# A change to a kernel

A Trainium2 kernel in raw Bass. Each change is traced through the code before it is run; then its result is given, and at the end why.

## The inputs

From the reference program:

~~~python
D_MODEL = 1024
BATCH = 1
SEQ = 512
DEPTH = 2
EPS = 1e-6
D_FF = 2816
RET_HEADS = 4
RET_DK = 128
RET_DV = 256
RET_QK = RET_HEADS * RET_DK
RET_V = RET_HEADS * RET_DV
RET_CHUNK = 128
ROPE_BASE = 10000.0
DIL_CONFIGS = ((128, 1), (512, 4), (2048, 16))
DIL_HEADS_PER_GROUP = 4
DIL_HEADS = DIL_HEADS_PER_GROUP * len(DIL_CONFIGS)
DIL_DH = 128
DIL_WIDTH = DIL_HEADS * DIL_DH
DIL_OUT = DIL_HEADS_PER_GROUP * DIL_DH
N_BUCKETS = 32
MAX_DISTANCE = 1024
NEG = -1e30
IN_SIZES = (RET_QK, RET_QK, RET_V, RET_V, DIL_WIDTH, DIL_WIDTH, DIL_WIDTH, D_MODEL, D_MODEL)
IN_WIDTH = sum(IN_SIZES)
IN_SPLITS = tuple(int(s) for s in np.cumsum(IN_SIZES)[:-1])
kernel_name = "hybrid_retention_dilated_macaron_encoder"
_drawn_inputs = setup_inputs
def setup_inputs(seed: int = 0) -> dict:
    key = jax.random.key(seed)
    ks = jax.random.split(key, 24)
    f32 = jnp.float32
    nrm = lambda k, shape, fan_in: jax.random.normal(k, shape, f32) * (fan_in ** -0.5)
    gain = lambda k, shape: 1.0 + 0.02 * jax.random.normal(k, shape, f32)
    decay_exp = (5.0 + jnp.arange(RET_HEADS, dtype=f32))[None, None, :] + \
        0.25 * jax.random.uniform(ks[9], (DEPTH, 2, RET_HEADS), f32)
    return {
        "x": jax.random.normal(ks[0], (BATCH, SEQ, D_MODEL), f32),
        "rel_bias": 0.2 * jax.random.normal(ks[1], (N_BUCKETS, DIL_HEADS), f32),
        "norm_ffn1": gain(ks[2], (DEPTH, D_MODEL)),
        "ffn1_gate": nrm(ks[3], (DEPTH, D_MODEL, D_FF), D_MODEL),
        "ffn1_up": nrm(ks[4], (DEPTH, D_MODEL, D_FF), D_MODEL),
        "ffn1_down": nrm(ks[5], (DEPTH, D_FF, D_MODEL), D_FF),
        "norm_mix": gain(ks[6], (DEPTH, D_MODEL)),
        "w_in": nrm(ks[7], (DEPTH, D_MODEL, IN_WIDTH), D_MODEL),
        "b_gate": 0.02 * jax.random.normal(ks[8], (DEPTH, 2 * D_MODEL), f32),
        "ret_decay_exp": decay_exp,
        "ret_norm": gain(ks[10], (DEPTH, RET_V)),
        "w_ret_o": nrm(ks[11], (DEPTH, RET_V, D_MODEL), RET_V),
        "dil_q_norm": gain(ks[12], (DEPTH, DIL_DH)),
        "dil_k_norm": gain(ks[13], (DEPTH, DIL_DH)),
        "w_dil_o": nrm(ks[14], (DEPTH, DIL_OUT, D_MODEL), DIL_OUT),
        "w_out": nrm(ks[15], (DEPTH, D_MODEL, D_MODEL), D_MODEL),
        "norm_ffn2": gain(ks[16], (DEPTH, D_MODEL)),
        "ffn2_gate": nrm(ks[17], (DEPTH, D_MODEL, D_FF), D_MODEL),
        "ffn2_up": nrm(ks[18], (DEPTH, D_MODEL, D_FF), D_MODEL),
        "ffn2_down": nrm(ks[19], (DEPTH, D_FF, D_MODEL), D_FF),
    }
def setup_inputs(seed=0):
    import zlib
    import numpy as np
    out = dict(_drawn_inputs(seed))
    spreads = {}
    factors = {'rel_bias': 3.463,
     'norm_ffn1': 3.932,
     'norm_mix': 2.862,
     'b_gate': 8.0,
     'ret_norm': 6.281,
     'dil_q_norm': 8.0,
     'dil_k_norm': 8.0,
     'norm_ffn2': 5.128}
    for name, (base, spread) in spreads.items():
        noise = np.random.default_rng([zlib.crc32(name.encode()), seed]).standard_normal(out[name].shape)
        drawn = base * np.exp(spread * noise) if base else spread * noise
        out[name] = __import__('jax').numpy.asarray(drawn.astype(out[name].dtype))
    for name, factor in factors.items():
        out[name] = (out[name] * factor).astype(out[name].dtype)
    return out
~~~

## The kernel

This version passes the check below. Parts that the changes do not touch are left out, as marked.

~~~python
import math
from typing import NamedTuple
import numpy as np
import concourse.bass as bass
from concourse import mybir
from contextlib import ExitStack
P = 128
SEQ, D_MODEL, DEPTH, D_FF = 512, 1024, 2, 2816
RET_HEADS, RET_DK, RET_DV = 4, 128, 256
DIL_GROUPS, DIL_HPG, DIL_DH = 3, 4, 128
N_BUCKETS, MAX_DISTANCE, EPS, NEG = 32, 1024, 1e-6, -1e30
KT = D_MODEL // P
NB = SEQ // P
C_RQ, C_RK, C_RV, C_RG = 0, 512, 1024, 2048
# ... lines 15 to 30 stand in the diff
NG, GT = 8, SEQ // 8
BIASES, DECAYS = 4 * P, NC * P
# ... lines 33 to 50 left out
FIRST_CREDIT = 9
FREE = 1
LO_CREDIT = 2
# ... lines 54 to 61 left out
TURNS = ((2, 1), (0, 0), (1, 3), (3, 2), (4, 1), (5, 0))
# ... lines 63 to 68 left out
def ffn_item(layer, f):
    return layer * ITEMS_LAYER + f * (FFN_ITEMS + MIX_UNITS)
def ffn_tile(layer, f):
    return layer * TILES_LAYER + f * (FFN_TILES + sum(MIX_TILES))
def build(nc, x, rel_bias, rows_t, ffn1_gate, ffn1_up, ffn1_down, w_in,
# ... lines 74 to 77 left out
    ds = bass.ds
# ... lines 79 to 88 left out
    down_v = [w.rearrange(rows, p=P) for w in (ffn1_down, ffn2_down)]
    ctx = ExitStack()
    with ctx:
        def sb(name, shape, dt=fp32):
            return ctx.enter_context(nc.sbuf_tensor(name, shape, dt))
        def sem(name):
            return ctx.enter_context(nc.semaphore(name))
        raw = sb("raw", [P, 3, 2048])
# ... lines 97 to 102 left out
        y_hi = sb("y_hi", [P, 12, SEQ], f32r)
        y_lo = sb("y_lo", [P, 12, SEQ], f32r)
# ... lines 105 to 142 left out
        PB = [ctx.enter_context(nc.psum_tensor(f"proj{i}", [P, SEQ], fp32)) for i in range(4)]
        AB = [ctx.enter_context(nc.psum_tensor(f"acc{i}", [P, SEQ], fp32)) for i in range(4)]
# ... lines 145 to 162 left out
        b11, b21, b12, b22 = (raw[:, which, k:k + PIECE] for which in (0, 1) for k in (0, PIECE))
        t1_sum = cos_sin[:, :, :].rearrange("p t n -> p (t n)")
        t4_sum, t2_sum = (flat[:, t * SEQ:(t + 2) * SEQ] for t in (10, 12))
        piece_src = (b11, t1_sum, b12, t2_sum, b21, t4_sum, b22)
# ... lines 167 to 173 stand in the diff
            return y[:, 2 * half:2 * half + 2, e * TOK:(e + 1) * TOK]
        n_sq, ssq = work[:, 0:8, :], work[:, 12, :]
# ... lines 176 to 199 left out
        first_hi, first_lo = sem("first_hi"), sem("first_lo")
        bias_mm, bias_evicted = sem("bias_mm"), sem("bias_evicted")
        bias_first = sem("bias_first")
        dstep, d_exp, d_log, decay_done = sem("dstep"), sem("d_exp"), sem("d_log"), sem("decay_done")
        bias_out, decay_out, bias_exp, decay_exp = (sem(k) for k in ("bias_out", "decay_out", "bias_exp", "decay_exp"))
        raw_landed = [sem("raw_landed0"), sem("raw_landed1")]
        qkv_landed = [sem(f"qkv_landed{i}") for i in range(6)]
        ffn_landed = [[sem(f"ffn_landed{which}{half}") for half in (0, 1)] for which in (0, 1)]
        down_landed = sem("down_landed")
        weights_hi, weights_lo, tiles_done = sem("weights_hi"), sem("weights_lo"), sem("tiles_done")
        gq_ready, h_hi_ready, h_lo_ready = sem("gq_ready"), sem("h_hi_ready"), sem("h_lo_ready")
        x_squared, ssq_added, norm_sum, norm_var = (sem(k) for k in ("x_squared", "ssq_added", "norm_sum", "norm_var"))
        norm_newton, norm_bcast = sem("norm_newton"), sem("norm_bcast")
        r_ready, rope_tables, r6_ready = sem("r_ready"), sem("rope_tables"), sem("r6_ready")
        gate_scaled, sig_ready, gated_ready, up_scaled = (sem(k) for k in ("gate_scaled", "sig_ready", "gated_ready", "up_scaled"))
        xn_ready, s_ready, op_hi_ready, op_lo_ready, t_ready, edge_ready = (
            sem(k) for k in ("xn_ready", "s_ready", "op_hi_ready", "op_lo_ready", "t_ready", "edge_ready"))
        c1_copied, u2_done, u3_done, c12_done, c21_done, c22_done = (
            sem(k) for k in ("c1_copied", "u2_done", "u3_done", "c12_done", "c21_done", "c22_done"))
        sig_lo_ready, sig_hi_ready, silu_lo_ready, silu_hi_ready = (
            sem(k) for k in ("sig_lo_ready", "sig_hi_ready", "silu_lo_ready", "silu_hi_ready"))
        hidden_ready, hid_hi, hid_lo, ffn_x = (sem(k) for k in ("hidden_ready", "hid_hi", "hid_lo", "ffn_x"))
# ... lines 222 to 245 left out
        def _(sp):
# ... lines 247 to 262 left out
            def qkv_cols(u, layer, n, i):
# ... lines 264 to 267 left out
                for col, blocks, step in TOKEN_COLS[t]:
                    sp.dma_start(v[:, :, :, at:at + blocks * P],
                                 win_v[:, ds(layer, 1), k0:k1, ds(col + n * step, blocks * P)]).then_inc(qkv_landed[i], 16)
                    at += blocks * P
            def gate_up(l, f, which, half, q):
                place = raw[:, which:which + 1, half * PIECE:(half + 1) * PIECE].rearrange("p o (k c) -> p o k c", c=GRP)
                w = (gate_v, up_v)[which][f]
                sp.dma_start(place, w[:, ds(l, 1), 4 * half:4 * half + 4, q * GRP:(q + 1) * GRP]).then_inc(ffn_landed[which][half], 16)
            def down_rows(l, f, q, place=raw[:, 2, :]):
                place = place.rearrange("p (o k c) -> p o k c", o=1, c=D_MODEL)
                for t in (0, 1):
                    sp.dma_start(place[:, :, t:t + 1, :], down_v[f][:, ds(l, 1), 2 * q + t:2 * q + t + 1, :]).then_inc(down_landed, 16)
            def ffn(l, f):
                def after(item):
                    sp.wait_ge(weights_lo, ffn_item(l, f) + item + 1 + LO_CREDIT)
                def whole(which, q):
                    gate_up(l, f, which, 0, q)
                    gate_up(l, f, which, 1, q)
# ... lines 286 to 296 left out
                if not (l or f):
                    sp.wait_ge(bias_out, 16 * 5)
                    down_rows(l, f, 0)
                after(2)
                whole(0, 2)
                after(3)
# ... lines 303 to 319 stand in the diff
                        if q + g + 1 == GROUPS:
                            break
                        for piece, which, half in ((1, 0, 0), (2, 1, 0), (5, 0, 1), (6, 1, 1)):
                            after(I + PROD * g + piece)
                            gate_up(l, f, which, half, q + g + 1)
# ... lines 325 to 399 left out
        def _(pool):
# ... lines 401 to 427 left out
            def weight_edges(l, f):
                F4, I0 = 2 * l + f, ffn_item(l, f) + LO_CREDIT + PAIR_ITEM
                def edges(n, item):
# ... lines 431 to 433 left out
                    if n:
                        pool.wait_ge(weights_lo, item + 2)
                        pool.wait_ge(t_ready, 2 * (FAST * F4 + n - 1) + 1)
                    pool.tensor_tensor(t1_sum, b12, b11, ALU.subtract).then_inc(edge_ready, 1)
# ... lines 438 to 449 stand in the diff
                    pool.wait_ge(ret_o_read, 4 * (4 * l + n) + 2)
                    pool.tensor_tensor(ret_sq[0], ret_sq[0], ret_sq[1], ALU.add).then_inc(ret_sq_added, 1)
                    pool.wait_ge(ret_sq_added, 4 * l + n + 1)
                    pool.wait_ge(ret_pv, 4 * (4 * l + n) + 4)
                    hi, lo = pt_split(y_hi_flat, n, 0), pt_split(y_lo_flat, n, 0)
# ... lines 455 to 461 left out
        def _(pe):
# ... lines 463 to 504 left out
            def ffn(l, f):
                F4, N, I0 = 2 * l + f, 3 * l + 2 * f, ffn_item(l, f)
                c0, g0 = PLAIN * F4, GROUPS * F4
                def split_done(item):
                    pe.wait_ge(weights_lo, I0 + item + 1 + LO_CREDIT)
                def two_pieces(slot):
                    return ring_hi[:, slot * PIECE:(slot + 2) * PIECE], ring_lo[:, slot * PIECE:(slot + 2) * PIECE]
                def gate(item, slot, q, first=False):
# ... lines 513 to 521 left out
                def up(slot, q, t, between={}):
                    pe.wait_ge(up_scaled, 2 * (c0 + q) + t + 1)
                    tile_of(*two_pieces(slot), PB[2 + t], t, between=between)
                def down_part(slot, half, m, bank, start, stop):
                    hi, lo = two_pieces(slot)
                    for t in (0, 1):
                        c = t * D_MODEL + m * P
                        last = three(bank[:, :], hi[:, c:c + P], lo[:, c:c + P], y_hi[:, 2 * half + t, :], y_lo[:, 2 * half + t, :],
                                     start and t == 0, stop and t == 1)
# ... lines 531 to 555 stand in the diff
                    pe.wait_ge(hid_lo, 2 * (g0 + q) + 2)
                    pe.wait_ge(ffn_x, 8 * (DOWNS * F4 + e) + 8)
                    for m in range(4):
                        first(m)
# ... lines 560 to 571 left out
                def product(item, slot, bank, op, adds):
                    split_done(item)
                    for t in (0, 1):
                        for k in range(4):
                            c = slot * PIECE + k * GRP + t * P
                            last = three(bank[:, t * TOK:(t + 1) * TOK], ring_hi[:, c:c + P], ring_lo[:, c:c + P],
# ... lines 578 to 595 stand in the diff
                if N == 0:
                    pe.wait_ge(bias_first, 1)
                up(2, 0, 0, between={5 if N == 0 else 3: [lambda: norm_sums(N)]})
# ... lines 599 to 603 left out
                up(0, 1, 0)
                up(0, 1, 1)
                split_done(4)
                pe.wait_ge(hid_lo, 2 * g0 + 2)
# ... lines 608 to 620 stand in the diff
                if i == 0:
                    pe.wait_ge(qk_ready, 6 * H + 6)
                elif i >= 2:
                    pe.wait_ge(dil_biased, BIASED[4] * H + BIASED[i - 1] + FREE)
                bank, t = AB[i % 2], slice(i * P, (i + 1) * P)
# ... lines 626 to 791 left out
                def gate(u, M, t, at=None, width=2 * P, between={}):
                    pe.wait_ge(mg_scaled, 2 * M + t + 1)
                    tile_cols(u, PB[t], t if at is None else at, width=width, between=between)
# ... lines 795 to 805 left out
                def gates(u, M):
                    begin(u)
                    gate(u, M, 0)
                    gate(u, M, 1)
# ... lines 810 to 895 left out
        def _(act):
# ... lines 897 to 905 left out
            def done(tile):
                act.wait_ge(tiles_done, tile + 1 + FIRST_CREDIT)
# ... lines 908 to 920 left out
            def first_split(l, f):
                act.wait_ge(ffn_landed[0][1], 16 * (GROUPS * (2 * l + f) + 1))
                act.wait_ge(ffn_landed[0][0], 16 * (GROUPS * (2 * l + f) + 1))
                act.wait_ge(tiles_done, ffn_tile(l, f) - 8 + FIRST_CREDIT)
                act.activation(ring_hi[:, 0:2048], raw[:, 0, :], ACT.Copy).then_inc(weights_hi, 1)
            def ffn(l, f):
                F4, N, T0 = 2 * l + f, 3 * l + 2 * f, ffn_tile(l, f)
                c0, g0 = PLAIN * F4, GROUPS * F4
                def free(tiles):
                    act.wait_ge(tiles_done, T0 + tiles + FIRST_CREDIT)
                def hi(slot, words, source):
                    act.activation(ring_hi[:, slot * PIECE:slot * PIECE + words], source, ACT.Copy).then_inc(weights_hi, 1)
                def whole(which, q, slot, tiles):
                    act.wait_ge(ffn_landed[which][0], 16 * (g0 + q + 1))
                    act.wait_ge(ffn_landed[which][1], 16 * (g0 + q + 1))
                    free(tiles)
                    hi(slot, 2048, raw[:, which, :])
                def down_hi(q, slot, tiles, source=raw[:, 2, :]):
                    act.wait_ge(down_landed, 32 * (g0 + q + 1))
                    free(tiles)
                    hi(slot, 2048, source)
                def sigmoids(q):
                    for t in (0, 1):
                        act.wait_ge(gate_scaled, 2 * (c0 + q) + t + 1 + 2)
                        act.activation(sig[:, t, :], gate_s[:, t, :], ACT.Sigmoid).then_inc(sig_ready, 1)
                def hidden_his(q):
                    half = (q + 1) % 2
                    for t in (0, 1):
                        act.wait_ge(hidden_ready, 2 * (g0 + q) + t + 1)
                        act.activation(y_hi[:, 2 * half + t, :], hidden[:, t, :], ACT.Copy).then_inc(hid_hi, 1)
# ... lines 951 to 958 stand in the diff
                        act.wait_ge(ffn_landed[1][1], 16 * (q + 1))
                    elif j < 3:
# ... lines 961 to 1011 stand in the diff
                if N == 0:
                    act.wait_ge(d_log, 2)
                    act.activation(dpos, dpos, ACT.Exp).then_inc(decay_done, 1)
                norm_copy(N)
                sigmoids(0)
                whole(1, 1, 0, 2)
# ... lines 1018 to 1036 stand in the diff
                if f == 0:
                    split(unit(l, 0))
                elif l < DEPTH - 1:
                    first_split(l + 1, 0)
# ... lines 1041 to 1191 left out
            def merge(l):
                def gate(M, m, t, half):
                    act.wait_ge(mg_scaled, 2 * M + t + 1 + 2)
                    act.activation(mg_sigm[half][:, t, :], mg_gate[half][:, t, :], ACT.Sigmoid,
                                   bias=par[:, ds(m + R_BG + KT * t, 1)]).then_inc(mg_sig, 1)
# ... lines 1197 to 1223 left out
                for p in range(1, KT // 2):
# ... lines 1225 to 1231 left out
                    gate(M0 + 2 * p + 1, 2 * p + 1, 0, 1)
                    split(at(5))
# ... lines 1234 to 1241 stand in the diff
            act.dma_start(ident[:, :], c_ident).then_inc(ident_in, 16)
            act.wait_ge(decay_in, 16)
# ... lines 1244 to 1282 left out
        def _(dve):
# ... lines 1284 to 1287 left out
            def done(tile):
                dve.wait_ge(tiles_done, tile + 1 + FIRST_CREDIT)
            def gained_lo(N, m):
                dve.wait_ge(h_hi_ready, 8 * N + m + 1)
                dve.scalar_tensor_tensor(h_lo[:, m, :], xs[:, m, :], pars[N // 3][:, R_N[N % 3] + m:R_N[N % 3] + m + 1],
                                         h_hi[:, m, :].bitcast(fp32), ALU.mult, ALU.subtract).then_inc(h_lo_ready, 1)
# ... lines 1294 to 1317 left out
            def first_split(l, f):
                dve.wait_ge(weights_hi, ffn_item(l, f) + 1)
                dve.tensor_tensor(ring_lo[:, 0:2048], raw[:, 0, :], ring_hi[:, 0:2048].bitcast(fp32), ALU.subtract).then_inc(weights_lo, 1)
            def ffn(l, f, norm_after):
                F4, N, I0, T0 = 2 * l + f, 3 * l + 2 * f, ffn_item(l, f), ffn_tile(l, f)
                c0, g0 = PLAIN * F4, GROUPS * F4
                def lo(item, slot, words, source):
                    dve.wait_ge(weights_hi, I0 + item + 1)
                    c = slice(slot * PIECE, slot * PIECE + words)
                    dve.tensor_tensor(ring_lo[:, c], source, ring_hi[:, c].bitcast(fp32), ALU.subtract).then_inc(weights_lo, 1)
                def gates(q, tile):
# ... lines 1329 to 1334 left out
                def ups(q, tile):
                    half = (q + 1) % 2
# ... lines 1337 to 1346 left out
                def add_down(e, tile, m, banks=AB * 2):
                    done(T0 + tile + m)
                    dve.wait_ge(ffn_x, 8 * (DOWNS * F4 + e) + m + 1)
                    dve.scalar_tensor_tensor(xs[:, m, :], banks[m][:, :], 0.5, xs[:, m, :], ALU.mult, ALU.add).then_inc(ffn_x, 1)
# ... lines 1351 to 1404 stand in the diff
                    piece_lo(i, 0, 5)
# ... lines 1406 to 1444 stand in the diff
                    if f == 0:
                        split(unit(l, 0))
# ... lines 1447 to 1468 left out
                                             ALU.mult, ALU.mult).then_inc(xn_ready, 1)
                lo(3, 0, 2048, raw[:, 1, :])
# ... lines 1471 to 1516 stand in the diff
            def dil_softmax(H, i):
# ... lines 1518 to 1520 left out
                bank, s_i = AB[i % 2], s_t[i]
# ... lines 1522 to 1712 left out
            def merge(l):
                def gate(tile, t, half):
                    done(tile)
                    dve.tensor_tensor(mg_gate[half][:, t, :], PB[t][:, :], r_b[:, :], ALU.mult).then_inc(mg_scaled, 1)
# ... lines 1717 to 1786 left out
                    merged_lo(M + 1, 1)
# ... lines 1788 to 1795 stand in the diff
                dve.sem_inc(s, 2)
            for s in (ret_p, dil_biased, ret_lo, dil_t_act, dil_lo, h_lo_ready, c12_done, c21_done, u2_done, silu_lo_ready):
                dve.sem_inc(s, FREE)
# ... lines 1799 to 1860 left out
    half = RET_DK // 2
# ... lines 1862 to 1890 left out
    group = p // 16
# ... lines 1892 to 1922 left out
~~~

## The check

Each version is built for the chip and then run in the instruction-level simulator with its race detector on. The run must end, and the outputs must be finite and agree with the reference within bounds. A version can fail by a data race, a semaphore race, a deadlock, NaN or inf, wrong values, a read of memory that it has not written, or a refusal by the build. The simulator fills memory that was never written with NaN and refuses most reads of bytes that still belong to an earlier tile. The race detector takes semaphore waits and drains, with what follows from them, as order. Queue order serves between TensorE's matmuls and transposes, except in the row-tile case below; on another engine it does not order a compute instruction's write after an earlier compute instruction's read, whatever the distance. It also counts as data races, when nothing orders them, two engines on one PSUM bank and 32-partition quadrant, reads included; two matmuls from different row tiles of one tiling mode into one bank and quadrant; and two Pool instructions in which different Q7 cores both read or both write the same 16 partitions, the cores being counted from each operand's start partition. A wait on an engine's compute instruction covers its earlier compute instructions. Most reads of SBUF or PSUM bytes last written under another tensor's name are refused, padding included.

## Change 1, to the kernel above

~~~diff
--- before.py
+++ after.py
@@ -15,16 +15,19 @@
 C_DQ, C_DK, C_DV, C_GR, C_GD = 3072, 4608, 6144, 7680, 8704
 GRP = 256
 GROUPS = D_FF // GRP
-PLAIN = 3
+PLAIN = 2
 FAST = GROUPS - PLAIN
 PAIRS = FAST // 2
 DOWNS = 2 + PAIRS
 PIECE, RING, PROD = 1024, 6, 7
 ITEMS_PAIR, TILES_PAIR = 2 * PROD + 2, 2 * PROD + 8
-PAIR_ITEM, PAIR_TILE = 3 * PLAIN, 4 * PLAIN + 16
+ODD_ITEM, ODD_TILE = 5, 16
+ODD_SLOTS = (4, 5, 0, 1, 4, 5, 0)
+PAIR_ITEM, PAIR_TILE = ODD_ITEM + PROD + 2, ODD_TILE + PROD + 8
 FFN_ITEMS, FFN_TILES = PAIR_ITEM + PAIRS * ITEMS_PAIR, PAIR_TILE + PAIRS * TILES_PAIR
 TOK = SEQ // 2
 S1, S3, N2, S4, A11, A12, A22 = range(7)
+OP_ORDER = (S1, S3, N2, S4, A11, A12, A22)
 PRODUCTS = ((0, A11), (1, S1), (3, S3), (2, N2), (0, A12), (3, A22), (1, S4))
 ADDED = 4
 NC, NT, WD = 2 * NB - 1, 2 * NB + 1, 2 * P
@@ -167,7 +170,7 @@
         down_second = flat[:, 6 * SEQ:10 * SEQ]
         c1, c22, u2, u3, silu_lo, silu_hi = (work[:, i, :] for i in range(6))
         c12, c21 = u2, u3
-        PLAIN_BANKS, PAIR_BANKS = AB + PB[0:2] + AB[0:2], AB + PB[2:4] + AB[0:2]
+        PAIR_BANKS = AB + PB[2:4] + AB[0:2]
         halves = lambda t: t.rearrange("p (t c) -> p t c", c=TOK)
         hidden_half = [hidden[:, :, 0:TOK], hidden[:, :, TOK:SEQ]]
         def y_half(y, half, e):
@@ -303,17 +306,14 @@
                 whole(1, 2)
                 after(4)
                 down_rows(l, f, 1)
-                after(5)
-                whole(0, 3)
-                after(6)
-                whole(1, 3)
-                after(7)
-                down_rows(l, f, 2)
+                sp.wait_ge(op_lo_ready, 7 * (2 * l + f) + 7)
+                down_rows(l, f, 2, down_second)
+                for piece, which, half in ((1, 0, 0), (2, 1, 0), (5, 0, 1), (6, 1, 1)):
+                    after(ODD_ITEM + piece)
+                    gate_up(l, f, which, half, 3)
                 for p in range(PAIRS):
-                    I, q = PAIR_ITEM + ITEMS_PAIR * p, PLAIN + 2 * p
+                    I, q = PAIR_ITEM + ITEMS_PAIR * p, PLAIN + 1 + 2 * p
                     after(I - 1)
-                    if p == 0:
-                        sp.wait_ge(op_lo_ready, 7 * (2 * l + f) + 7)
                     down_rows(l, f, q)
                     down_rows(l, f, q + 1, down_second)
                     for g in (0, 1):
@@ -438,12 +438,15 @@
                     pool.wait_ge(edge_ready, 2 * (FAST * F4 + n) + 1)
                     pool.wait_ge(ffn_landed[1][1], 16 * (q + 1))
                     pool.tensor_tensor(b12, b22, b12, ALU.subtract).then_inc(edge_ready, 1)
+                first = ffn_item(l, f) + LO_CREDIT + ODD_ITEM
                 if F4 == 0:
                     pool.wait_ge(decay_out, 16)
                 else:
-                    pool.wait_ge(weights_lo, I0)
-                for n in range(FAST):
-                    edges(n, I0 + ITEMS_PAIR * ((n - 1) // 2) + PROD * ((n - 1) % 2))
+                    pool.wait_ge(weights_lo, first)
+                edges(0, 0)
+                edges(1, first)
+                for n in range(2, FAST):
+                    edges(n, I0 + ITEMS_PAIR * ((n - 2) // 2) + PROD * (n % 2))
             for l in range(DEPTH):
                 weight_edges(l, 0)
                 with pool.Fori(0, RET_HEADS) as n:
@@ -531,25 +534,27 @@
                     return last
                 def bank_free(e, m):
                     pe.wait_ge(ffn_x, 8 * (DOWNS * F4 + e) + m + 5)
-                def down_two(item, e, q, slot):
+                def down_odd(item):
                     split_done(item)
-                    pe.wait_ge(hid_lo, 2 * (g0 + q) + 2)
-                    first = lambda m: down_part(slot, 0, m, PLAIN_BANKS[m], True, False)
+                    F = FAST * F4
+                    pe.wait_ge(hid_lo, 2 * (g0 + 1) + 2)
+                    first = lambda m: down_part(2, 0, m, PAIR_BANKS[m], True, False)
                     for m in range(4):
-                        bank_free(e, m)
+                        bank_free(1, m)
                         first(m)
-                    pe.wait_ge(gate_scaled, 2 * (c0 + q) + 6)
+                    pe.wait_ge(u2_done, F + 1 + FREE)
                     first(4)
+                    pe.wait_ge(c21_done, F + 1 + FREE)
                     first(5)
                     split_done(item + 1)
-                    pe.wait_ge(hid_lo, 2 * (g0 + q) + 4)
+                    pe.wait_ge(hid_lo, 2 * (g0 + 2) + 2)
                     for m in range(KT):
                         if m >= 6:
-                            pe.wait_ge(ffn_x, 8 * (DOWNS * F4 + e) + m + 3)
+                            pe.wait_ge(ffn_x, 8 * (DOWNS * F4 + 1) + m + 3)
                             first(m)
-                        down_part(slot + 2, 1, m, PLAIN_BANKS[m], False, True).then_inc(tiles_done, 1)
+                        down_part(4, 1, m, PAIR_BANKS[m], False, True).then_inc(tiles_done, 1)
                 def down_pair(item, i, slot):
-                    e, q, F = 2 + i, PLAIN + 2 * i, FAST * F4 + 2 * i + 1
+                    e, q, F = 2 + i, PLAIN + 1 + 2 * i, FAST * F4 + 2 * i + 2
                     first = lambda m: down_part(slot, 0, m, PAIR_BANKS[m], True, False)
                     second = lambda m: down_part(slot + 2, 1, m, PAIR_BANKS[m], False, True).then_inc(tiles_done, 1)
                     split_done(item)
@@ -578,18 +583,17 @@
                                          op_hi[op][:, k, :], op_lo[op][:, k, :], k == 0 and t == 0 and not adds,
                                          k == 3 and t == 1, adds)
                     last.then_inc(tiles_done, 1)
+                def group(F, item, slots, bank3_free, bank2_free):
+                    free = ((silu_lo_ready, F + FREE), (c12_done, F + FREE), bank3_free, bank2_free,
+                            (c1_copied, F + 1), (u3_done, F + 1), (c22_done, F + 1))
+                    for j, (bank, op) in enumerate(PRODUCTS):
+                        pe.wait_ge(*free[j])
+                        product(item + j, slots[j], PB[bank], op, j >= ADDED)
                 def pair(i):
-                    I = PAIR_ITEM + ITEMS_PAIR * i
-                    for g in (0, 1):
-                        F = FAST * F4 + 2 * i + g
-                        added = DOWNS * F4 + 2 + i
-                        free = ((silu_lo_ready, F + FREE), (c12_done, F + FREE), (ffn_x, 8 * added + 6), (ffn_x, 8 * added + 5),
-                                (c1_copied, F + 1), (u3_done, F + 1), (c22_done, F + 1))
-                        if g:
-                            free = free[:2] + ((c21_done, F + FREE), (u2_done, F + FREE)) + free[4:]
-                        for j, (bank, op) in enumerate(PRODUCTS):
-                            pe.wait_ge(*free[j])
-                            product(I + PROD * g + j, (PROD * g + j) % RING, PB[bank], op, j >= ADDED)
+                    I, F, added = PAIR_ITEM + ITEMS_PAIR * i, FAST * F4 + 1 + 2 * i, DOWNS * F4 + 2 + i
+                    slots = [j % RING for j in range(2 * PROD)]
+                    group(F, I, slots[:PROD], (ffn_x, 8 * added + 6), (ffn_x, 8 * added + 5))
+                    group(F + 1, I + PROD, slots[PROD:], (c21_done, F + 1 + FREE), (u2_done, F + 1 + FREE))
                     down_pair(I + 2 * PROD, i, 2)
                 gate(0, 0, 0, True)
                 split_done(1)
@@ -608,13 +612,14 @@
                 for m in range(KT):
                     bank_free(0, m)
                     down_part(2, 1, m, AB[m % 4], True, True).then_inc(tiles_done, 1)
-                gate(5, 4, 2)
-                split_done(6)
-                up(0, 2, 0)
-                up(0, 2, 1)
-                down_two(7, 1, 1, 2)
-                pe.wait_ge(op_lo_ready, 7 * F4 + 7)
-                pe.wait_ge(ffn_x, 8 * (DOWNS * F4 + 2) + 6)
+                pe.wait_ge(gate_scaled, 2 * (c0 + 1) + 4)
+                pe.wait_ge(up_scaled, 2 * (c0 + 1) + 4)
+                for j, (bank, op) in enumerate(PRODUCTS):
+                    pe.wait_ge(op_lo_ready, 7 * F4 + OP_ORDER.index(op) + 1)
+                    if j >= ADDED:
+                        pe.wait_ge((c1_copied, u3_done, c22_done)[j - ADDED], FAST * F4 + 1)
+                    product(ODD_ITEM + j, ODD_SLOTS[j], PB[bank], op, j >= ADDED)
+                down_odd(ODD_ITEM + PROD)
                 with pe.Fori(0, PAIRS) as i:
                     pair(i)
             def dil_scores(H, i):
@@ -951,8 +956,7 @@
                 def operand_hi(op, ready):
                     act.wait_ge(*ready)
                     act.activation(op_hi[op], op_src[op], ACT.Copy).then_inc(op_hi_ready, 1)
-                def piece_hi(i, g, j, tiles):
-                    F, q = FAST * F4 + 2 * i + g, g0 + PLAIN + 2 * i + g
+                def piece_hi(F, q, j, slot, tiles):
                     if j in (0, 4):
                         act.wait_ge(ffn_landed[0][j // 4], 16 * (q + 1))
                     elif j == 6:
@@ -961,51 +965,56 @@
                         act.wait_ge(edge_ready, 2 * F + j)
                     else:
                         act.wait_ge(t_ready, 2 * F + (1 if j == 3 else 2))
-                    free(PAIR_TILE + TILES_PAIR * i + tiles)
-                    hi((PROD * g + j) % RING, PIECE, piece_src[j])
+                    free(tiles)
+                    hi(slot, PIECE, piece_src[j])
+                def odd_hi(j, tiles):
+                    piece_hi(FAST * F4, g0 + PLAIN, j, ODD_SLOTS[j], tiles)
+                def pair_hi(i, g, j, tiles):
+                    piece_hi(FAST * F4 + 1 + 2 * i + g, g0 + PLAIN + 1 + 2 * i + g, j, (PROD * g + j) % RING,
+                             PAIR_TILE + TILES_PAIR * i + tiles)
+                def c1_copy(F, tile):
+                    free(tile + 1)
+                    act.wait_ge(u2_done, F + FREE)
+                    act.activation(c1, PB[0][:, :], ACT.Copy).then_inc(c1_copied, 1)
+                def sigmoid_lo(F, q, tile):
+                    free(tile + 5)
+                    act.wait_ge(hidden_ready, 2 * q)
+                    act.activation(silu_lo, PB[0][:, :], ACT.Sigmoid).then_inc(sig_lo_ready, 1)
+                def sigmoid_hi(F):
+                    act.wait_ge(c21_done, F + 1 + FREE)
+                    act.activation(silu_hi, c21, ACT.Sigmoid).then_inc(sig_hi_ready, 1)
+                def hidden_hi(q, half, n):
+                    act.wait_ge(hidden_ready, 2 * q + n + 1)
+                    act.activation(y_half(y_hi, half, 1 - n), hidden_half[1 - n], ACT.Copy).then_inc(hid_hi, 1)
                 def pair(i, last):
-                    B, F, q = PAIR_TILE + TILES_PAIR * i, FAST * F4 + 2 * i, g0 + PLAIN + 2 * i
-                    def c1_copy(g):
-                        free(B + PROD * g + 1)
-                        act.wait_ge(u2_done, F + g + FREE)
-                        act.activation(c1, PB[0][:, :], ACT.Copy).then_inc(c1_copied, 1)
-                    def sigmoid_lo(g):
-                        free(B + PROD * g + 5)
-                        act.wait_ge(hidden_ready, 2 * (q + g))
-                        act.activation(silu_lo, PB[0][:, :], ACT.Sigmoid).then_inc(sig_lo_ready, 1)
-                    def sigmoid_hi(g):
-                        act.wait_ge(c21_done, F + g + 1 + FREE)
-                        act.activation(silu_hi, c21, ACT.Sigmoid).then_inc(sig_hi_ready, 1)
-                    def hidden_hi(g, n):
-                        act.wait_ge(hidden_ready, 2 * (q + g) + n + 1)
-                        act.activation(y_half(y_hi, g, 1 - n), hidden_half[1 - n], ACT.Copy).then_inc(hid_hi, 1)
-                    piece_hi(i, 0, 2, 0)
-                    piece_hi(i, 0, 3, 0)
-                    piece_hi(i, 0, 4, 0)
-                    piece_hi(i, 0, 5, 0)
-                    c1_copy(0)
-                    piece_hi(i, 0, 6, 1)
-                    piece_hi(i, 1, 0, 2)
-                    piece_hi(i, 1, 1, 3)
-                    piece_hi(i, 1, 2, 4)
-                    sigmoid_lo(0)
-                    piece_hi(i, 1, 3, 5)
-                    sigmoid_hi(0)
-                    piece_hi(i, 1, 4, 6)
-                    hidden_hi(0, 0)
-                    piece_hi(i, 1, 5, 7)
-                    hidden_hi(0, 1)
-                    piece_hi(i, 1, 6, 8)
-                    c1_copy(1)
+                    B, F, q = PAIR_TILE + TILES_PAIR * i, FAST * F4 + 1 + 2 * i, g0 + PLAIN + 1 + 2 * i
+                    pair_hi(i, 0, 2, 0)
+                    pair_hi(i, 0, 3, 0)
+                    pair_hi(i, 0, 4, 0)
+                    pair_hi(i, 0, 5, 0)
+                    c1_copy(F, B)
+                    pair_hi(i, 0, 6, 1)
+                    pair_hi(i, 1, 0, 2)
+                    pair_hi(i, 1, 1, 3)
+                    pair_hi(i, 1, 2, 4)
+                    sigmoid_lo(F, q, B)
+                    pair_hi(i, 1, 3, 5)
+                    sigmoid_hi(F)
+                    pair_hi(i, 1, 4, 6)
+                    hidden_hi(q, 0, 0)
+                    pair_hi(i, 1, 5, 7)
+                    hidden_hi(q, 0, 1)
+                    pair_hi(i, 1, 6, 8)
+                    c1_copy(F + 1, B + PROD)
                     down_hi(q - g0, 2, B + 10)
                     down_hi(q - g0 + 1, 4, B + 12, down_second)
-                    sigmoid_lo(1)
-                    sigmoid_hi(1)
-                    hidden_hi(1, 0)
-                    hidden_hi(1, 1)
+                    sigmoid_lo(F + 1, q + 1, B + PROD)
+                    sigmoid_hi(F + 1)
+                    hidden_hi(q + 1, 1, 0)
+                    hidden_hi(q + 1, 1, 1)
                     if not last:
-                        piece_hi(i + 1, 0, 0, -8)
-                        piece_hi(i + 1, 0, 1, -8)
+                        pair_hi(i + 1, 0, 0, -8)
+                        pair_hi(i + 1, 0, 1, -8)
                 if N:
                     whole(1, 0, 2, 0)
                 whole(0, 1, 4, 0)
@@ -1018,19 +1027,29 @@
                 hidden_his(0)
                 down_hi(0, 2, 4)
                 sigmoids(1)
-                whole(0, 2, 4, 6)
+                odd_hi(0, 6)
                 for n, op in enumerate((S1, S3, N2, S4)):
                     operand_hi(op, (s_ready, 4 * F4 + n + 1))
-                whole(1, 2, 0, 8)
+                odd_hi(1, 6)
+                for op in (A11, A12, A22):
+                    operand_hi(op, (tiles_done, T0 + 8 + FIRST_CREDIT))
+                odd_hi(2, 8)
+                odd_hi(3, 8)
                 hidden_his(1)
-                down_hi(1, 2, 16)
-                sigmoids(2)
-                down_hi(2, 4, 18)
-                hidden_his(2)
-                for op in (A11, A12, A22):
-                    operand_hi(op, (tiles_done, T0 + 20 + FIRST_CREDIT))
-                piece_hi(0, 0, 0, -8)
-                piece_hi(0, 0, 1, -8)
+                F, q = FAST * F4, g0 + PLAIN
+                act.wait_ge(gated_ready, 2 * (c0 + 2))
+                c1_copy(F, ODD_TILE)
+                odd_hi(4, ODD_TILE + 1)
+                odd_hi(5, ODD_TILE + 2)
+                odd_hi(6, ODD_TILE + 3)
+                down_hi(1, 2, ODD_TILE)
+                sigmoid_lo(F, q, ODD_TILE)
+                down_hi(2, 4, ODD_TILE + 6, down_second)
+                sigmoid_hi(F)
+                hidden_hi(q, 1, 0)
+                hidden_hi(q, 1, 1)
+                pair_hi(0, 0, 0, -8)
+                pair_hi(0, 0, 1, -8)
                 with act.Fori(0, PAIRS - 1) as i:
                     pair(i, False)
                 pair(PAIRS - 1, True)
@@ -1234,8 +1253,9 @@
                     gate(M0 + 2 * p + 1, 2 * p + 1, 1, 1)
                     if p < KT // 2 - 1:
                         split(at(6))
+                    else:
+                        first_split(l, 1)
                     merged_hi(M0 + 2 * p + 1, 1)
-                first_split(l, 1)
             act.sem_inc(qkv_read, QKV_CREDIT)
             act.dma_start(d_e[:, :], decay_rows).then_inc(decay_in, 16)
             act.dma_start(params[:, :], rows_t).then_inc(params_in, 16)
@@ -1351,54 +1371,53 @@
                 def operand_lo(n, op):
                     dve.wait_ge(op_hi_ready, 7 * F4 + n + 1)
                     dve.tensor_tensor(op_lo[op], op_src[op], op_hi[op].bitcast(fp32), ALU.subtract).then_inc(op_lo_ready, 1)
-                def t2(i, g):
-                    dve.wait_ge(edge_ready, 2 * (FAST * F4 + 2 * i + g) + 2)
+                def t2(F):
+                    dve.wait_ge(edge_ready, 2 * F + 2)
                     dve.tensor_tensor(t2_sum, t1_sum, b22, ALU.subtract).then_inc(t_ready, 1)
-                def t4(i, g):
-                    dve.wait_ge(ffn_landed[0][1], 16 * (g0 + PLAIN + 2 * i + g + 1))
-                    dve.wait_ge(t_ready, 2 * (FAST * F4 + 2 * i + g) + 1)
+                def t4(F, q):
+                    dve.wait_ge(ffn_landed[0][1], 16 * (q + 1))
+                    dve.wait_ge(t_ready, 2 * F + 1)
                     dve.tensor_tensor(t4_sum, t2_sum, b21, ALU.add).then_inc(t_ready, 1)
+                def odd_lo(j):
+                    lo(ODD_ITEM + j, ODD_SLOTS[j], PIECE, piece_src[j])
                 def piece_lo(i, g, j):
                     lo(PAIR_ITEM + ITEMS_PAIR * i + PROD * g + j, (PROD * g + j) % RING, PIECE, piece_src[j])
+                def sums(F, tile):
+                    done(T0 + tile + 3)
+                    dve.wait_ge(c1_copied, F + 1)
+                    dve.tensor_tensor(u2, c1, PB[2][:, :], ALU.add).then_inc(u2_done, 1)
+                    dve.wait_ge(u2_done, F + 1 + FREE)
+                    dve.tensor_tensor(u3, u2, PB[3][:, :], ALU.add).then_inc(u3_done, 1)
+                    dve.wait_ge(u3_done, F + 1)
+                    dve.tensor_tensor(c22, u3, PB[1][:, :], ALU.add).then_inc(c22_done, 1)
+                def gate_hi(F, tile):
+                    done(T0 + tile + 5)
+                    dve.wait_ge(c22_done, F + 1)
+                    dve.tensor_tensor(c21, u2, PB[3][:, :], ALU.add).then_inc(c21_done, 1)
+                def silu_low(F):
+                    dve.wait_ge(sig_lo_ready, F + 1)
+                    dve.tensor_tensor(silu_lo, PB[0][:, :], silu_lo, ALU.mult).then_inc(silu_lo_ready, 1)
+                def hidden_hi(F, q):
+                    dve.wait_ge(sig_hi_ready, F + 1)
+                    dve.tensor_tensor(silu_hi, c21, silu_hi, ALU.mult).then_inc(silu_hi_ready, 1)
+                    dve.wait_ge(silu_hi_ready, F + 1)
+                    dve.wait_ge(hid_lo, 2 * q)
+                    dve.tensor_tensor(hidden_half[1], halves(c22), halves(silu_hi), ALU.mult).then_inc(hidden_ready, 1)
+                def up_lo(F, tile):
+                    done(T0 + tile + 6)
+                    dve.wait_ge(c21_done, F + 1 + FREE)
+                    dve.tensor_tensor(c12, u2, PB[1][:, :], ALU.add).then_inc(c12_done, 1)
+                def hidden_lo(F):
+                    dve.wait_ge(c12_done, F + 1 + FREE)
+                    dve.wait_ge(silu_lo_ready, F + 1 + FREE)
+                    dve.tensor_tensor(hidden_half[0], halves(c12), halves(silu_lo), ALU.mult).then_inc(hidden_ready, 1)
+                def y_low(q, half, n):
+                    dve.wait_ge(hid_hi, 2 * q + n + 1)
+                    dve.tensor_tensor(y_half(y_lo, half, 1 - n), hidden_half[1 - n], y_half(y_hi, half, 1 - n).bitcast(fp32),
+                                      ALU.subtract).then_inc(hid_lo, 1)
                 def pair(i, last):
                     B, I = PAIR_TILE + TILES_PAIR * i, PAIR_ITEM + ITEMS_PAIR * i
-                    G = g0 + PLAIN + 2 * i
-                    def sums(g):
-                        F = FAST * F4 + 2 * i + g
-                        done(T0 + B + PROD * g + 3)
-                        dve.wait_ge(c1_copied, F + 1)
-                        dve.tensor_tensor(u2, c1, PB[2][:, :], ALU.add).then_inc(u2_done, 1)
-                        dve.wait_ge(u2_done, F + 1 + FREE)
-                        dve.tensor_tensor(u3, u2, PB[3][:, :], ALU.add).then_inc(u3_done, 1)
-                        dve.wait_ge(u3_done, F + 1)
-                        dve.tensor_tensor(c22, u3, PB[1][:, :], ALU.add).then_inc(c22_done, 1)
-                    def gate_hi(g):
-                        done(T0 + B + PROD * g + 5)
-                        dve.wait_ge(c22_done, FAST * F4 + 2 * i + g + 1)
-                        dve.tensor_tensor(c21, u2, PB[3][:, :], ALU.add).then_inc(c21_done, 1)
-                    def silu_low(g):
-                        dve.wait_ge(sig_lo_ready, FAST * F4 + 2 * i + g + 1)
-                        dve.tensor_tensor(silu_lo, PB[0][:, :], silu_lo, ALU.mult).then_inc(silu_lo_ready, 1)
-                    def hidden_hi(g):
-                        F = FAST * F4 + 2 * i + g
-                        dve.wait_ge(sig_hi_ready, F + 1)
-                        dve.tensor_tensor(silu_hi, c21, silu_hi, ALU.mult).then_inc(silu_hi_ready, 1)
-                        dve.wait_ge(silu_hi_ready, F + 1)
-                        dve.wait_ge(hid_lo, 2 * (G + g))
-                        dve.tensor_tensor(hidden_half[1], halves(c22), halves(silu_hi), ALU.mult).then_inc(hidden_ready, 1)
-                    def up_lo(g):
-                        done(T0 + B + PROD * g + 6)
-                        dve.wait_ge(c21_done, FAST * F4 + 2 * i + g + 1 + FREE)
-                        dve.tensor_tensor(c12, u2, PB[1][:, :], ALU.add).then_inc(c12_done, 1)
-                    def hidden_lo(g):
-                        F = FAST * F4 + 2 * i + g
-                        dve.wait_ge(c12_done, F + 1 + FREE)
-                        dve.wait_ge(silu_lo_ready, F + 1 + FREE)
-                        dve.tensor_tensor(hidden_half[0], halves(c12), halves(silu_lo), ALU.mult).then_inc(hidden_ready, 1)
-                    def y_low(g, n):
-                        dve.wait_ge(hid_hi, 2 * (G + g) + n + 1)
-                        dve.tensor_tensor(y_half(y_lo, g, 1 - n), hidden_half[1 - n], y_half(y_hi, g, 1 - n).bitcast(fp32),
-                                          ALU.subtract).then_inc(hid_lo, 1)
+                    F, q = FAST * F4 + 1 + 2 * i, g0 + PLAIN + 1 + 2 * i
                     piece_lo(i, 0, 2)
                     piece_lo(i, 0, 3)
                     piece_lo(i, 0, 4)
@@ -1406,39 +1425,39 @@
                     piece_lo(i, 0, 6)
                     piece_lo(i, 1, 0)
                     piece_lo(i, 1, 1)
-                    sums(0)
+                    sums(F, B)
                     piece_lo(i, 1, 2)
-                    t2(i, 1)
-                    silu_low(0)
-                    gate_hi(0)
+                    t2(F + 1)
+                    silu_low(F)
+                    gate_hi(F, B)
                     piece_lo(i, 1, 3)
-                    up_lo(0)
-                    hidden_hi(0)
-                    t4(i, 1)
-                    hidden_lo(0)
+                    up_lo(F, B)
+                    hidden_hi(F, q)
+                    t4(F + 1, q + 1)
+                    hidden_lo(F)
                     piece_lo(i, 1, 4)
-                    y_low(0, 0)
+                    y_low(q, 0, 0)
                     piece_lo(i, 1, 5)
-                    y_low(0, 1)
+                    y_low(q, 0, 1)
                     piece_lo(i, 1, 6)
-                    sums(1)
+                    sums(F + 1, B + PROD)
                     lo(I + 2 * PROD, 2, 2048, raw[:, 2, :])
                     lo(I + 2 * PROD + 1, 4, 2048, down_second)
-                    gate_hi(1)
-                    silu_low(1)
-                    hidden_hi(1)
-                    up_lo(1)
-                    hidden_lo(1)
-                    y_low(1, 0)
-                    y_low(1, 1)
+                    gate_hi(F + 1, B + PROD)
+                    silu_low(F + 1)
+                    hidden_hi(F + 1, q + 1)
+                    up_lo(F + 1, B + PROD)
+                    hidden_lo(F + 1)
+                    y_low(q + 1, 1, 0)
+                    y_low(q + 1, 1, 1)
                     e, D = 2 + i, B + 2 * PROD
                     if not last:
                         piece_lo(i + 1, 0, 0)
                         piece_lo(i + 1, 0, 1)
                         for m in range(4):
                             add_down(e, D, m, PAIR_BANKS)
-                        t2(i + 1, 0)
-                        t4(i + 1, 0)
+                        t2(F + 2)
+                        t4(F + 2, q + 2)
                         for m in range(4, KT):
                             add_down(e, D, m, PAIR_BANKS)
                         return
@@ -1471,46 +1490,55 @@
                 ups(0, 2)
                 lo(4, 2, 2048, raw[:, 2, :])
                 gates(1, 4)
-                lo(5, 4, 2048, raw[:, 0, :])
+                F, q = FAST * F4, g0 + PLAIN
                 dve.wait_ge(xn_ready, 8 * (F4 + 1))
                 dve.tensor_tensor(s_acc, xn21, xn22, ALU.add).then_inc(s_ready, 1)
                 dve.wait_ge(s_ready, 4 * F4 + 1)
                 dve.tensor_tensor(xn21, xn11, xn21, ALU.subtract).then_inc(s_ready, 1)
                 operand_lo(0, S1)
                 dve.tensor_tensor(s_acc, xn11, s_acc, ALU.subtract).then_inc(s_ready, 1)
-                add_down(0, 8, 0)
                 operand_lo(1, S3)
-                add_down(0, 8, 1)
                 dve.wait_ge(s_ready, 4 * F4 + 3)
                 operand_lo(2, N2)
-                add_down(0, 8, 2)
                 dve.tensor_tensor(s_acc, xn12, s_acc, ALU.add).then_inc(s_ready, 1)
-                add_down(0, 8, 3)
-                lo(6, 0, 2048, raw[:, 1, :])
-                for m in range(4, 6):
-                    add_down(0, 8, m)
+                odd_lo(0)
                 dve.wait_ge(s_ready, 4 * F4 + 4)
                 operand_lo(3, S4)
-                for m in range(6, KT):
-                    add_down(0, 8, m)
-                ups(1, 6)
-                lo(7, 2, 2048, raw[:, 2, :])
-                gates(2, 16)
-                lo(8, 4, 2048, raw[:, 2, :])
-                ups(2, 18)
+                odd_lo(1)
                 operand_lo(4, A11)
                 for m in range(4):
-                    add_down(1, 20, m, PLAIN_BANKS)
+                    add_down(0, 8, m)
                 operand_lo(5, A12)
                 operand_lo(6, A22)
-                add_down(1, 20, 4, PLAIN_BANKS)
+                add_down(0, 8, 4)
+                add_down(0, 8, 5)
+                t2(F)
+                add_down(0, 8, 6)
+                odd_lo(2)
+                add_down(0, 8, 7)
+                odd_lo(3)
+                t4(F, q)
+                ups(1, 6)
+                for j in (4, 5, 6):
+                    odd_lo(j)
+                sums(F, ODD_TILE)
+                lo(ODD_ITEM + PROD, 2, 2048, raw[:, 2, :])
+                silu_low(F)
+                gate_hi(F, ODD_TILE)
+                hidden_hi(F, q)
+                lo(ODD_ITEM + PROD + 1, 4, 2048, down_second)
+                up_lo(F, ODD_TILE)
+                hidden_lo(F)
+                y_low(q, 1, 0)
+                y_low(q, 1, 1)
                 piece_lo(0, 0, 0)
                 piece_lo(0, 0, 1)
-                add_down(1, 20, 5, PLAIN_BANKS)
-                add_down(1, 20, 6, PLAIN_BANKS)
-                t2(0, 0)
-                add_down(1, 20, 7, PLAIN_BANKS)
-                t4(0, 0)
+                for m in range(4):
+                    add_down(1, ODD_TILE + PROD, m, PAIR_BANKS)
+                t2(F + 1)
+                t4(F + 1, q + 1)
+                for m in range(4, KT):
+                    add_down(1, ODD_TILE + PROD, m, PAIR_BANKS)
                 with dve.Fori(0, PAIRS - 1) as i:
                     pair(i, False)
                 pair(PAIRS - 1, True)
@@ -1788,8 +1816,9 @@
                 first_split(l, 1)
                 for m in range(KT):
                     add_out(unit(l, MERGE_BASE + MERGE_UNITS - 1), 4 * l + KT // 2 - 1, m, LAST_BANKS)
-                    if m:
-                        gained_lo(3 * l + 2, m - 1)
+                    if m > 1:
+                        gained_lo(3 * l + 2, m - 2)
+                gained_lo(3 * l + 2, KT - 2)
                 gained_lo(3 * l + 2, KT - 1)
             dve.sem_inc(weights_lo, LO_CREDIT)
             for s in (gate_scaled, up_scaled, mg_scaled, mg_y):
~~~

### Trace

1. Hunks in order:
   - Constants: PLAIN 2, FAST 9, PAIRS 4, DOWNS 6; new ODD_ITEM 5, ODD_TILE 16, ODD_SLOTS; PAIR_ITEM 14, PAIR_TILE 31; OP_ORDER.
   - PLAIN_BANKS goes; PAIR_BANKS = AB0-3, PB2, PB3, AB0, AB1.
   - SP: `down_rows(l, f, 2, down_second)`, four piece loads for q=3, pairs from q=3.
   - Pool: `edges` gets a group 0 of its own.
   - PE: `down_odd`, `group`, seven odd products.
   - ACT: helpers take F, q and tile; new odd sequence; `first_split(l, 1)` moves before the last `merged_hi`.
   - DVE: same helpers, new order; `gained_lo` lags two.

2. Item counts. Items 0-4 are gate0, up0, gate1, up1, down0; 5-11 the odd pieces; 12 and 13 the downs; 14 the first pair. ACT emits odd 0-6, `down_hi(1, 2, ODD_TILE)`, `down_hi(2, 4, ...)`, then pair pieces. DVE emits `odd_lo` 0-6, `lo(ODD_ITEM + PROD...)`, `lo(ODD_ITEM + PROD + 1...)`, `piece_lo(0, 0, 0)`. Both orders agree. Groups are 2+1+8 = 11, equal to 2816/256. Tiles: 8 plain, 8 down, 7 odd, 8 down = 31, as PAIR_TILE says.

3. Ring slots. Gate1 holds slots 4,5 until tile 6; odd 0 and 1 wait `free(6)`. Up1 holds 0,1 until tile 8; odd 2 and 3 wait 8. Odd 4, 5, 6 reuse 4, 5, 0 after tiles 17, 18, 19, which are products 0, 1, 2. Product 2 reads slot 0, so 19 is exact. Down q=1 takes 2,3 after tile 16, when down0 has ended. Down q=2 takes 4,5 after 22, past products 4 and 5. Pair piece 0 takes slot 0 after 31-8 = 23, past product 6. No slot is overwritten early.

4. Raw pieces. After odd piece 1, SP reloads b11; after 2, b12; after 5, b21; after 6, b22. t1 reads b11 in the Pool edge, before odd item 1. t2 reads b22 before `odd_lo(3)`; t4 reads b21 before `odd_lo(5)`. Pool's second edge waits `weights_lo` at first+2, the odd t1 low part, and `t_ready` 2*FAST*F4+1, the odd t2. For n=2, item I0 is pair group 0; n=3 gives I0+7, n=4 I0+16, n=8 I0+48. Each names group n-1. In SP, p=3 has q=9: it loads 10 and breaks at 11.

5. Could the two down loads meet one wait in the wrong order? `down_rows(1)` and `down_rows(2)` share `down_landed`, with ACT waiting 32*(g0+2) then 32*(g0+3). The Trainium skill's DMA page warns that a later DMA's increments can fill an earlier threshold. The existing pair issues two such calls back to back on SP and waits at the same two thresholds, and that form is accepted by this check. The new spacing is wider, so it adds no new kind of overlap; some doubt stays.

6. Operands. DVE emits S1, S3, N2, S4, A11, A12, A22, and PE waits by `OP_ORDER.index(op) + 1`: A11 needs 5, S1 1, S3 2, N2 3, A12 6, A22 7, S4 4. The A operands now wait tile T0+8. The last plain gate or up matmul is tile 7, so the old operand is finished. S4 rewrites `s_acc` right after `operand_lo(2, N2)`. Is that write after read newly exposed? `operand_lo(0, S1)` followed by the in-place `s_acc` write had the same adjacency before and is retained, and the RAW side has `wait_ge(s_ready, 4 * F4 + 3)`. No different condition arises.

7. PSUM. Before product 0, PE waits `gate_scaled` and `up_scaled` at 2*(c0+1)+4; with credit 2 that is both q=1 reads, so PB0-3 are free. Added products wait c1, u3, c22 at F+1. In `down_odd`, m 0-3 wait `bank_free(1, m)`, count m+13, which with credit 8 is `add_down(0, m+4)`. PB2 waits u2 at F+2, PB3 c21 at F+2, this group's last readers. m=6 waits 8+9 = 17, `add_down(1, 0)`. Pair 0 waits 22 for PB3 and 21 for PB2: adds m=5 and m=4. Exact.

8. Hidden halves. q=1 uses half 0, the odd q=2 uses half 1; `down_odd` reads half 0 with slot 2 and half 1 with slot 4. Half 1's old reader is down0; ACT passed tile 17 and DVE tile 20 before rewriting. Waits on `hid_lo` 2*(g0+1)+2 and 2*(g0+2)+2 fit.

9. Work area. `down_second`, t2 and t4 may now be written before `ups(1, 6)`. Do they alias the gate or sigmoid buffers? Their declarations are left out. The old SP gate for `down_second` was also `op_lo_ready`, and the new `gated_ready` wait stands before `c1_copy`, which fits those buffers under work 0-3 rather than under the t slots. `c1_copy` also follows `hidden_his(1)`, hence `ups(1)` and all operand reads. The printed lines show no conflict.

10. Deadlock walk, F4=0. DVE: `lo(4)`, `gates(1)`, S stages, `odd_lo(0)`, `odd_lo(1)` (Pool edge 0 needs only landed q=2 and `decay_out`), A operands, down0 adds. PE runs down0 without the odd group. `t2` precedes ACT's `odd_hi(3)` need. `ups(1)` follows, releasing `hidden_his(1)` and product 0; `c1_copy` needs tile 17, `sums` needs tile 20 and c1, product 4 needs c1. DVE's `odd_lo(4..6)` need only tiles 17-19. `sigmoid_lo` needs product 4, `gate_hi` product 5, `up_lo` product 6. ACT's `down_hi(2)` at tile 22 needs u3, already produced in `sums`. For F4>0 Pool waits for items 0-4, also complete. No cycle.

11. Merge tail. ACT's moved `first_split(l, 1)` waits `ffn_tile(l, 1) - 8` tiles and the loads. The last eight tiles are the ones `add_out` reads for the last unit, the consumers of `merged_hi`; earlier tiles do not need it on the printed lines. SP's issue condition for those loads and the last split's place on DVE are left out. `split(at(6))` held the same position in earlier p, so the pattern fits. Item order stays at(5), then first_split.

12. `gained_lo`: m=2..7 give 0..5, then 6 and 7. All eight appear once in order, each behind its `h_hi_ready`.

13. Nothing printed fails. The riskiest new access is `t2(F)` and `down_second` before `ups(1, 6)`; `operand_lo` order and `op_lo_ready` close what is visible, and `c1_copy` is closed by `act.wait_ge(gated_ready, 2 * (c0 + 2))`. The forecast is a pass, with residual risk of a race there or a stall at the merge tail.

Verdict before the run: it passes the check (chance of passing: 75 in 100).

### Result

The version failed with a semaphore race.

~~~text
SemaphoreRace: Activation (I-10607) waits for semaphore $139 down_landed >= 64, which can be met by SP (I-79) (incremented it to 48), SP (I-80) (incremented it to 64) and also by SP (I-82) (incremented it to 80), SP (I-83) (incremented it to 96): on hardware the wait may pass after either.
~~~

## Trying a fix

Activation's wait for `down_landed` >= 64 is `down_hi(1, 2, ODD_TILE)`. SP I-79 and I-80, `down_rows(l, f, 1)`, raise the count to 48 and 64; SP I-82 and I-83, `down_rows(l, f, 2, down_second)`, raise it to 80 and 96. Between the two calls the change left only a wait for `op_lo_ready`, which orders the second call after neither Activation's wait nor the first call's landing, so its increments can fill the threshold while group 1's rows are missing. Formerly `after(7)` stood between. Step 5 excused this by the pair, but there Activation likely first meets `ffn_landed` of piece loads issued behind both calls; the odd pieces were loaded before them. It is enough that the second call's increments follow those the wait counts. An SP wait for that landing supplies this and keeps the early load.

~~~diff
--- before.py
+++ after.py
@@ -308,4 +308,5 @@
                 down_rows(l, f, 1)
                 sp.wait_ge(op_lo_ready, 7 * (2 * l + f) + 7)
+                sp.wait_ge(down_landed, 32 * (GROUPS * (2 * l + f) + 2))
                 down_rows(l, f, 2, down_second)
                 for piece, which, half in ((1, 0, 0), (2, 1, 0), (5, 0, 1), (6, 1, 1)):
~~~

The increments to 80 and 96 now follow those to 48 and 64, so the wait for 64 cannot pass on the wrong loads; the count scales with `GROUPS` as Activation's does. The wait needs only loads SP has already issued, so no cycle arises. The residual risk is a second fault: `down_second` and `t2(F)` are written before `ups(1, 6)`, over buffers whose declarations are left out, and the moved `first_split(l, 1)` is not fully visible. Chance of passing: 70 in 100.

The patched version passed the check.

The run confirms the cure: in the odd group, group 2's down load now follows the landing of group 1's, and no fault hidden behind the race appeared in the simulator; the patched version was not run on a chip. The two loads no longer overlap, and SP stands still until the first has landed. The pair's two `down_rows` calls keep the bare form and still lean on later loads for their order.

## Why change 1 failed

The rule that decides is the settled one for counting waits: a DMA's uncounted increment that the waiter does not already know to have landed must be ordered after the wait or after the increments that it counts. The Trainium skill's DMA page gives the ground: engines finish independently, so a later DMA's increments can fill an earlier threshold. Before the change `after(7)`, the low split of group 1's rows, protected these lines. A chip is exposed to stale weights in `raw[:, 2, :]`, though the long lead makes that unlikely (not run).

The trace in hindsight. Step 5 went wrong. It quoted the DMA page's warning, then took from "that form is accepted by this check" and "The new spacing is wider" that the change "adds no new kind of overlap", which is false.

It never asked why the pair form passed. In the odd group the q=3 loads also follow both `down_rows`, but ACT first waits for them in `pair_hi(0, 0, 0, -8)`, after `down_hi(1, 2, ODD_TILE)`. In a pair ACT meets such loads in the group 1 pieces, before `down_hi(q - g0, 2, B + 10)`. That this is what lets the pair pass is inferred from the order of the lines; no message says it. Listing SP's issue order beside ACT's waits would have shown the difference.

On a chip the pair's cover is conditional. Completion is not FIFO per issuing engine; a later load's full count speaks for an earlier load only on the DMA engines that both use.

Step 13's "Nothing printed fails" falls with step 5.

To carry over. When a change moves a DMA that shares a semaphore with an earlier one, check that the later DMA's increments are ordered after the consumer's wait on the earlier count, or after the increments that this wait counts. If a similar pair passes, find the exact wait that covers it before reusing the argument.
